# A change to a kernel

A Trainium2 kernel in raw Bass. Each change is traced through the code before it is run; then its result is given, and at the end why.

## The inputs

From the reference program:

~~~python
D_MODEL = 1024
BATCH = 1
SEQ = 256
DEPTH = 2
CHUNK = 64
Q_BLOCK = 128
HEAD_DIM = 64
NORM_EPS = 1e-6
NEG_INF = -1e30
MLA_HEADS = 6
MLA_NOPE = 64
MLA_ROPE = 32
MLA_V = 64
Q_LORA = 256
KV_LORA = 128
ROPE_THETA = 10000.0
SB_HEADS = 5
FOX_HEADS = 5
N_BRANCH = 3
PEER_HEADS = 8
N_KEYS = 128
N_EXPERTS = N_KEYS * N_KEYS
D_KEY = 256
HALF_KEY = D_KEY // 2
PEER_TOPK = 16
PEER_BLOCK = 128
SB_W = SB_HEADS * HEAD_DIM
FOX_W = FOX_HEADS * HEAD_DIM
MLA_OUT = MLA_HEADS * MLA_V
MLA_QK = MLA_NOPE + MLA_ROPE
IN_SPLITS = (Q_LORA, KV_LORA, MLA_ROPE, SB_W, SB_W, SB_W, FOX_W, FOX_W, FOX_W, FOX_HEADS, N_BRANCH * D_MODEL)
D_IN = sum(IN_SPLITS)
IN_OFFSETS = tuple(int(o) for o in np.cumsum(IN_SPLITS)[:-1])
kernel_name = 'hybrid_mla_stickbreak_fox_peer'
_drawn_inputs = setup_inputs
def setup_inputs(seed: int = 0) -> dict:
    key = jax.random.key(seed)
    ks = jax.random.split(key, 24)
    f32 = jnp.float32
    def w(k, shape, fan_in):
        return jax.random.normal(k, shape, f32) * (fan_in ** -0.5)
    def gain(k, shape):
        return 1.0 + 0.05 * jax.random.normal(k, shape, f32)
    L = DEPTH
    x = jax.random.normal(ks[0], (BATCH, SEQ, D_MODEL), f32)
    offs = jax.random.randint(ks[1], (BATCH, 1), 0, 64, dtype=jnp.int32) * CHUNK
    positions = (offs + jnp.arange(SEQ, dtype=jnp.int32)[None, :]).astype(jnp.int32)
    return {
        'x': x,
        'positions': positions,
        'norm1_g': gain(ks[2], (L, D_MODEL)),
        'w_in': w(ks[3], (L, D_MODEL, D_IN), D_MODEL),
        'mla_q_norm_g': gain(ks[4], (L, Q_LORA)),
        'w_uq': w(ks[5], (L, Q_LORA, MLA_HEADS * MLA_QK), Q_LORA),
        'mla_kv_norm_g': gain(ks[6], (L, KV_LORA)),
        'w_ukv': w(ks[7], (L, KV_LORA, MLA_HEADS * (MLA_NOPE + MLA_V)), KV_LORA),
        'fox_b_f': 3.0 + 1.0 * jax.random.normal(ks[8], (L, FOX_HEADS), f32),
        'w_o_mla': w(ks[9], (L, MLA_OUT, D_MODEL), MLA_OUT),
        'w_o_sb': w(ks[10], (L, SB_W, D_MODEL), SB_W),
        'w_o_fox': w(ks[11], (L, FOX_W, D_MODEL), FOX_W),
        'b_gate': 0.1 * jax.random.normal(ks[12], (L, N_BRANCH * D_MODEL), f32),
        'w_out': w(ks[13], (L, D_MODEL, D_MODEL), D_MODEL),
        'norm2_g': gain(ks[14], (L, D_MODEL)),
        'peer_w_q': w(ks[15], (L, D_MODEL, PEER_HEADS * D_KEY), D_MODEL),
        'peer_sub_keys': w(ks[16], (L, 2, N_KEYS, HALF_KEY), HALF_KEY),
        'peer_u': w(ks[17], (L, N_EXPERTS, D_MODEL), D_MODEL),
        'peer_v': w(ks[18], (L, N_EXPERTS, D_MODEL), PEER_HEADS),
        'final_norm_g': gain(ks[19], (D_MODEL,)),
    }
def setup_inputs(seed=0):
    import zlib
    import numpy as np
    out = dict(_drawn_inputs(seed))
    spreads = {}
    factors = {}
    for name, (base, spread) in spreads.items():
        noise = np.random.default_rng([zlib.crc32(name.encode()), seed]).standard_normal(out[name].shape)
        drawn = base * np.exp(spread * noise) if base else spread * noise
        out[name] = __import__('jax').numpy.asarray(drawn.astype(out[name].dtype))
    for name, factor in factors.items():
        out[name] = (out[name] * factor).astype(out[name].dtype)
    return out
~~~

## The kernel

This version passes the check below. Parts that the changes do not touch are left out, as marked.

~~~python
from contextlib import ExitStack
import numpy as np
import concourse.bass as bass
from concourse import mybir
F32 = mybir.dt.float32
F32R = mybir.dt.float32r
I32 = mybir.dt.int32
U32 = mybir.dt.uint32
ALU = mybir.AluOpType
ACT = mybir.ActivationFunctionType
AX = mybir.AxisListType
P = 128
D = 1024
KD = D // P
SEQ = 256
NT = SEQ // P
DEPTH = 2
CHUNK = 64
HD = 64
EPS = 1e-6
NEG = -1e30
LOWEST = -3.0e38
MH, MNOPE, MROPE, MV = 6, 64, 32, 64
MQK = MNOPE + MROPE
QL, KVL = 256, 128
SH, FH = 5, 5
PH, NK, HALF, TOPK = 8, 128, 128, 16
NEXP = NK * NK
W3 = SH * HD
GATES0 = QL + KVL + MROPE + 6 * W3 + FH
NG = 3 * D // P
SCALE_A = float(MQK) ** -0.5
SCALE_H = float(HD) ** -0.5
INV_SQRT2PI = float(1.0 / (2.0 * np.pi))
PI_IN = 3.1415925
TWO_PI = (6.28125, 0.0019350051879882812, 3.019915981956753e-07)
C_ID, C_IOTA, C_START, C_DSTART, C_I16, C_FREQ, C_END = 0, 128, 256, 272, 288, 304, 320
M_MLA, M_FOX, M_STRICT, M_TRIU, M_END = 0, 256, 512, 768, 1024
B_OF = [TOPK // (a + 1) for a in range(TOPK)]
STARTS = [sum(B_OF[:a]) for a in range(TOPK)]
NCAND = sum(B_OF)
SEGMENTS = [(0, 1, 16), (1, 1, 8), (2, 1, 5), (3, 1, 4), (4, 1, 3), (5, 3, 2), (8, 8, 1)]
JOBS = (
    [("cq", "w_in", 0, QL, KD, P, True), ("ckv", "w_in", QL, 256, KD, P, True)]
    + [("qs", "w_in", 416, W3, KD, P, False), ("ks", "w_in", 416 + W3, W3, KD, P, False)]
    + [("uq", "w_uq", 0, MH * MQK, 2, P, True), ("ukv", "w_ukv", 0, MH * (MNOPE + MV), 1, P, True)]
    + [("vs", "w_in", 416 + 2 * W3, W3, KD, P, True)]
    + [("qf", "w_in", 416 + 3 * W3, W3, KD, P, False), ("kf", "w_in", 416 + 4 * W3, W3, KD, P, False)]
    + [("vf", "w_in", 416 + 5 * W3, W3 + FH + 1, KD, P, True)]
    + [("gate", "w_in", GATES0 + 256 * n, 256, KD, P, False) for n in range(12)]
    + [(f"wo{br}", s, 512 * h, 512, 3, r, False) for h in range(2)
       for br, (s, r) in enumerate((("w_o_mla", P), ("w_o_sb", 64), ("w_o_fox", 64)))]
    + [("wout", "w_out", 256 * n, 256, KD, P, True) for n in range(4)]
    + [("wq", "peer_w_q", 256 * n, 256, KD, P, False) for n in range(8)]
)
NJ = len(JOBS)
J_GATE = [j for j, x in enumerate(JOBS) if x[0] == "gate"]
J_WO = J_GATE[-1] + 1
J_WOUT = J_WO + 6
J_WQ = J_WOUT + 4
SLOT = max(x[3] * x[4] for x in JOBS)
NRAW = 3
def groups_of(j):
    name, _, _, w, _, _, tokens = JOBS[j]
    if tokens:
        n = w // 2 if w > 512 or name == "uq" else w
        return [(tt, c, n) for tt in range(NT) for c in range(0, w, n)]
    return [(None, c, min(P, w - c)) for c in range(0, w, P)]
GROUPS = [groups_of(j) for j in range(NJ)]
FIRST = [sum(len(g) for g in GROUPS[:j]) for j in range(NJ + 1)]
NBANK = 3
HEADS = (MH, SH, FH)
UNITS = [(br, qt) for br in range(3) for qt in range(NT)]
def pt_batches(u):
    br, qt = UNITS[u]
    blocks = [(h, kt) for h in range(HEADS[br]) for kt in range(qt + 1)]
    return [blocks[n:n + 4] for n in range(0, len(blocks), 4)]
PT0 = [sum(len(pt_batches(v)) for v in range(u)) for u in range(len(UNITS) + 1)]
def g1(l, k): return l * KD + k
def g2(l, k): return (DEPTH + l) * KD + k
def gb(l, n): return 2 * DEPTH * KD + l * NG + n
def gq(l, k): return 2 * DEPTH * KD + DEPTH * NG + 2 * l + k
def gkv(l): return 2 * DEPTH * KD + DEPTH * NG + 2 * DEPTH + l
NVEC = gkv(DEPTH)
NU = len(UNITS)
PER_LAYER = {
# ... lines 87 to 100 left out
    "keyT": 1, "keyTc": 1, "sc": 8, "scc": NT,
    "ge": NT, "gexp": NT, "slot": NT, "slotT": NT, "slotTc": NT,
    "oh1": SEQ // 4, "oh2": SEQ // 4, "k2": SEQ // 4, "g": SEQ // 4, "gc": SEQ // 4,
    "ut": NK, "uhi": NK, "ulo": NK, "s": NK, "gelu": NK,
    "w": NK, "wsp": NK, "wl": NK, "vhi": NK, "vlo": NK, "v": NK, "xnew": 4,
}
def build(nc, t_in, out):
    ctx = ExitStack()
    base = -(-nc.sbuf_base // 64) * 64
    def at(name, shape, off, dt=F32):
        return nc.alloc_sbuf_tensor_at(name, shape, dt, offset=base + off)
    def sem(name):
        return ctx.enter_context(nc.semaphore(name))
    with ctx:
# ... lines 115 to 125 left out
        lf = st[:, 62:72].rearrange("p (t h) -> p t h", t=NT)
        nlf = st[:, 72:82].rearrange("p (t h) -> p t h", t=NT)
        cumq = st[:, 82:92].rearrange("p (t h) -> p t h", t=NT)
        bf = st[:, 92:92 + DEPTH * FH].rearrange("p (l h) -> p l h", l=DEPTH)
        S0 = 26880
        u_raw = [at(f"u_raw{i}", [P, D], S0 + 4096 * i) for i in range(2)]
        v_raw = [at(f"v_raw{i}", [P, D], S0 + 8192 + 4096 * i) for i in range(2)]
        u_hi = [at(f"u_hi{i}", [P, D], S0 + 16384 + 4096 * i, F32R) for i in range(2)]
        u_lo = [at(f"u_lo{i}", [P, D], S0 + 24576 + 4096 * i, F32R) for i in range(2)]
        v_hi = [at(f"v_hi{i}", [P, D], S0 + 32768 + 4096 * i, F32R) for i in range(2)]
        v_lo = [at(f"v_lo{i}", [P, D], S0 + 40960 + 4096 * i, F32R) for i in range(2)]
        wgt = at("wgt", [P, SEQ], S0 + 49152)
        w_hi = [at(f"w_hi{i}", [P, SEQ], S0 + 50176 + 1024 * i, F32R) for i in range(2)]
        w_lo = [at(f"w_lo{i}", [P, SEQ], S0 + 52224 + 1024 * i, F32R) for i in range(2)]
        G = at("G", [P, SEQ, NK], S0 + 54272)
        R0 = S0 + 16384
        sc = at("sc", [P, NT, 16 * NK], R0)
        slotT = at("slotT", [P, 3, SEQ], R0 + 16384)
        oh1 = [at(f"oh1_{i}", [P, 4, NK], R0 + 19456 + 2048 * i) for i in range(2)]
        oh2 = [at(f"oh2_{i}", [P, 4, NK], R0 + 23552 + 2048 * i) for i in range(2)]
        vtop = at("vtop", [P, 16, 16], R0 + 27648)
        itop = at("itop", [P, 16, 16], R0 + 28672, U32)
        itf = at("itf", [P, 16, 16], R0 + 29696)
        cand = at("cand", [P, PH, NCAND], R0 + 30720)
        slots = at("slots", [P, 3, P], R0 + 32320)
        selv = at("selv", [P, PH, 16], R0 + 33856)
        selp = at("selp", [P, PH, 16], R0 + 34368, U32)
        posf = at("posf", [P, P], R0 + 34880)
        sub = at("sub", [P, P], R0 + 35392)
        dtop = at("dtop", [P, PH, 16], R0 + 35904)
        key2 = [at(f"key2_{i}", [P, 4], R0 + 36480 + 32 * i) for i in range(2)]
        gsum = at("gsum", [P, 2, PH], R0 + 36416)
        M0 = S0
        A = at("A", [P, MH, SEQ], M0)
        B = at("B", [P, MH, SEQ], M0 + 6144)
        k_full = at("k_full", [P, NT, MH, MQK], M0 + 6144)
        rope_t = at("rope_t", [P, 4, MH, 16], M0)
        PT = at("PT", [P, 12, P], M0 + 12288)
        raw = [at(f"raw{i}", [P, SLOT], M0 + 18432 + 4 * SLOT * i) for i in range(NRAW)]
        WH0 = M0 + 18432 + 4 * SLOT * NRAW
        wb_hi = [at(f"wb_hi{i}", [P, SLOT], WH0 + 4 * SLOT * i, F32R) for i in range(2)]
        wb_lo = [at(f"wb_lo{i}", [P, SLOT], WH0 + 4 * SLOT * (2 + i), F32R) for i in range(2)]
        Q0 = WH0 + 16 * SLOT
        gates = at("gates", [P, NG, SEQ], Q0)
        xn = at("xn", [P, NT, D], Q0)
        keys = at("keys", [P, 2, P], Q0 + 8192)
        keysT = at("keysT", [P, 2, P], Q0 + 9216)
        C = at("C", [P, MH, SEQ], Q0 + 24576)
        q_tok = at("q_tok", [P, NT, MH * MQK], Q0 + 24576)
        yacc = at("yacc", [P, 4, SEQ], Q0 + 24576)
        ytmp = at("ytmp", [P, 2, SEQ], Q0 + 28672)
        cq = at("cq", [P, NT, QL], Q0 + 30720)
        ckv = at("ckv", [P, NT, KVL + MROPE], Q0 + 32768)
        v_s = at("v_s", [P, NT, W3], Q0 + 34048)
        v_f = at("v_f", [P, NT, W3 + FH + 1], Q0 + 36608)
        X0 = Q0 + 39232
        qT = at("qT", [P, 2, 3, SEQ], X0)
        kT = at("kT", [P, 2, 5, SEQ], X0 + 6144)
        v_m = at("v_m", [P, NT, MH * MV], X0 + 16384)
        mqk = at("mqk", [P, 2, MH, SEQ], X0 + 19456)
        y_hi = at("y_hi", [P, KD, SEQ], X0, F32R)
        y_lo = at("y_lo", [P, KD, SEQ], X0 + 8192, F32R)
        O0 = X0 + 31744
        o_hi = at("o_hi", [P, 3, 3, SEQ], O0, F32R)
        o_lo = at("o_lo", [P, 3, 3, SEQ], O0 + 9216, F32R)
        c_hi = at("c_hi", [P, 3, SEQ], O0, F32R)
        c_lo = at("c_lo", [P, 3, SEQ], O0 + 3072, F32R)
        pq = at("pq", [P, 2 * PH, SEQ], O0)
        masks = at("masks", [P, M_END], O0 + 18432)
        vecs = at("vecs", [P, P], M0)
        pos_i = at("pos_i", [P, NT], M0 + 512, I32)
        pos = at("pos", [P, NT], M0 + 544)
        ang = at("ang", [P, NT, 16], M0 + 576)
        turns_i = at("turns_i", [P, NT, 16], M0 + 704, I32)
        turns = at("turns", [P, NT, 16], M0 + 832)
        half_s = at("half_s", [P, NT, 16], M0 + 960)
        gain_f = at("gain_f", [P, D], M0 + 1088)
        y_out = at("y_out", [P, NT, D], M0 + 8192)
        ps = ctx.enter_context(nc.psum_tensor("ps", [P, 8, 512], F32))
        ps_score = ps[:, 3:6, :].rearrange("p b (h k) -> p (b h) k", k=SEQ)
        ps_norm = ps[:, 3:7, :].rearrange("p b (h k) -> p (b h) k", k=SEQ)
        ps_pt = ps[:, 6, :]
        ps_o = ps[:, 7, :].rearrange("p (h k) -> p h k", k=P)
        ps_ut = ps[:, 0:2, :].rearrange("p b n -> p (b n)")
        s_boot = sem("s_boot")
        s_bootT = sem("s_bootT")
        s_vecT = sem("s_vecT")
        s_ang = sem("s_ang")
        s_sin = sem("s_sin")
        s_trig = sem("s_trig")
        s_dve = sem("s_dve")
        s_act = sem("s_act")
        s_gain = sem("s_gain")
        s_fss = sem("s_fss")
        s_frt = sem("s_frt")
        s_fms = sem("s_fms")
        s_y = sem("s_y")
        s_out = sem("s_out")
        landed, total = [], [0] * NRAW
        for j in range(NJ):
            total[j % NRAW] += 16 * (2 if JOBS[j][5] < P else 1)
            landed.append(total[j % NRAW])
        sems = {n: sem(f"s_{n}") for n in PER_LAYER}
        for n, k in (("land", NRAW), ("free", NBANK), ("landu", 2), ("landv", 2)):
            sems[n] = [sem(f"s_{n}{i}") for i in range(k)]
        class Layer:
            def __init__(self, l):
                self.l = l
            def __getitem__(self, name):
                return sems[name]
            def had(self, name, i=0):
                if name == "land":
                    return self.l * total[i]
                if name == "free":
                    return self.l * ((FIRST[NJ] - i + NBANK - 1) // NBANK)
                return self.l * (16 * NK // 2 if name in ("landu", "landv") else PER_LAYER[name])
        L = [Layer(l) for l in range(DEPTH)]
        def chunk(buf, j):
            return buf[:, 0:JOBS[j][3] * JOBS[j][4]].rearrange("p (k n) -> p k n", k=JOBS[j][4])
        def parts(j):
            k, r = JOBS[j][4], JOBS[j][5]
            return [(P, 0, k)] if r == P else [(P, 0, k - 1), (r, k - 1, k)]
        block = ctx.enter_context(nc.Block())
        @block.sync
        def _(sp):
            sp.dma_start(x[:, :, :], t_in["x"][0].rearrange("(t p) d -> p t d", p=P)).then_inc(s_boot, 16)
            sp.dma_start(cst[:, :], t_in["consts"][:, 0:C_END]).then_inc(s_boot, 16)
            for t, r0, n in (("norm1_g", g1(0, 0), DEPTH * KD), ("norm2_g", g2(0, 0), DEPTH * KD),
                             ("b_gate", gb(0, 0), DEPTH * NG), ("mla_q_norm_g", gq(0, 0), DEPTH * 2),
                             ("mla_kv_norm_g", gkv(0), DEPTH)):
                sp.dma_start(vecs[r0:r0 + n, :], t_in[t].rearrange("l (k p) -> (l k) p", p=P)).then_inc(s_boot, 16)
            sp.dma_start(pos_i[:, :], t_in["positions"][0].rearrange("(t p) -> p t", p=P),
                         allow_slow_non_contiguous=True).then_inc(s_boot, 16)
            sp.dma_start(st[:, 92:92 + DEPTH * FH], t_in["fox_b_f"].rearrange("l h -> (l h)").partition_broadcast(P)).then_inc(s_boot, 16)
            for l in range(DEPTH):
                s = L[l]
                if l:
                    sp.wait_ge(L[l - 1]["xnew"], L[l - 1].had("xnew") + 4)
                sp.dma_start(masks[:, :], t_in["consts"][:, C_END:C_END + M_END]).then_inc(s["masks"], 16)
                for j, (name, src, c0, w, kt, last, _) in enumerate(JOBS):
                    if j >= NRAW:
                        sp.wait_ge(s["wlo"], s.had("wlo") + j - NRAW + 1)
                    if name == "wq" and JOBS[j - 1][0] == "wout":
                        sp.wait_ge(s["ylo"], s.had("ylo") + KD)
                        sp.dma_start(keys[:, :, :], t_in["peer_sub_keys"][l].rearrange("s n c -> n s c")).then_inc(s["keys"], 16)
                    for rows, k0, k1 in parts(j):
                        sp.dma_start(chunk(raw[j % NRAW], j)[0:rows, k0:k1, :],
                                     t_in[src][l, k0 * P:(k1 - 1) * P + rows, c0:c0 + w].rearrange(
                                         "(k p) n -> p k n", p=rows)).then_inc(s["land"][j % NRAW], 16)
                sp.wait_ge(s["ylo"], s.had("ylo") + KD)
                def load_block(b, i):
                    sp.dma_start(u_raw[i][:, :], t_in["peer_u"][l, bass.ds(b * P, P), :]).then_inc(s["landu"][i], 16)
                def load_v(b, i):
                    sp.dma_start(v_raw[i][:, :], t_in["peer_v"][l, bass.ds(b * P, P), :]).then_inc(s["landv"][i], 16)
                for i in range(2):
                    load_block(i, i)
                    load_v(i, i)
                with sp.Fori(1, NK // 2) as n:
                    for i in range(2):
                        sp.wait_ge(s["ut"], s.had("ut") + 2 * n + (i - 1))
                        load_block(2 * n + i, i)
                        sp.wait_ge(s["vlo"], s.had("vlo") + 2 * n + (i - 1))
                        load_v(2 * n + i, i)
            sp.wait_ge(L[-1]["v"], L[-1].had("v") + NK)
            sp.dma_start(gain_f[:, :], t_in["final_norm_g"].partition_broadcast(P)).then_inc(s_gain, 16)
            for tt in range(NT):
                sp.wait_ge(s_y, tt + 1)
                sp.dma_start(out[0, tt * P:(tt + 1) * P, :], y_out[:, tt, :]).then_inc(s_out, 16)
            sp.wait_ge(s_out, 16 * NT)
        @block.gpsimd
        def _(pool):
            for l in range(DEPTH):
                s = L[l]
                if l:
                    pool.wait_ge(L[l - 1]["xnew"], L[l - 1].had("xnew") + 4)
                pool.memset(kT[HD:P, :, 0:4:2, :], 0.0).then_inc(s["kz"], 1)
                pool.memset(kT[0:HD, :, 1:4:2, :], 0.0).then_inc(s["kz"], 1)
                for tt in range(NT):
                    pool.wait_ge(s["slotTc"], s.had("slotTc") + tt + 1)
                    first = tt * 32
                    def one_hot(g, i, t0, reuse):
                        if reuse:
                            pool.wait_ge(s["g"], s.had("g") + g - 1)
                        pool.tensor_copy(key2[i][:, :], slotT[:, 1, bass.ds(t0, 4)]).then_inc(s["k2"], 1)
                        pool.wait_ge(s["k2"], s.had("k2") + g + 1)
                        for t in range(4):
                            ins = pool.tensor_scalar(oh2[i][:, t, :], iota, key2[i][:, t:t + 1], None, ALU.is_equal)
                        ins.then_inc(s["oh2"], 1)
                    for i in range(2):
                        one_hot(first + i, i, (first + i) * 4, tt > 0)
                    with pool.Fori(1, 16) as n:
                        for i in range(2):
                            one_hot(2 * n + (first + i), i, 8 * n + (first + i) * 4, True)
        @block.scalar
        def _(act):
            count = [0]
            def link(ins):
                count[0] += 1
                ins.then_inc(s_act, 1)
                act.wait_ge(s_act, count[0])
            act.wait_ge(s_bootT, 1)
            act.activation(vecT[:, 0:NVEC], ps[:, 0, 0:NVEC], ACT.Copy).then_inc(s_vecT, 1)
            act.wait_ge(s_ang, 1)
            act.activation(trig[:, :, 1, :], ang[:, :, :], ACT.Sin).then_inc(s_sin, 1)
            act.activation(half_s[:, :, :], ang[:, :, :], ACT.Sin, scale=0.5).then_inc(s_sin, 1)
            for l in range(DEPTH):
                s = L[l]
                def split_hi(j):
                    act.wait_ge(s["land"][j % NRAW], s.had("land", j % NRAW) + landed[j])
                    if j >= 2:
                        act.wait_ge(s["pj"], s.had("pj") + FIRST[j - 1])
                    ps_ = parts(j)
                    for rows, k0, k1 in ps_:
                        ins = act.activation(chunk(wb_hi[j % 2], j)[0:rows, k0:k1, :],
                                             chunk(raw[j % NRAW], j)[0:rows, k0:k1, :], ACT.Copy)
                    ins.then_inc(s["whi"], 1)
                def evac(j, n):
                    name = JOBS[j][0]
                    g = FIRST[j] + n
                    _, c0, rows = GROUPS[j][n]
                    act.wait_ge(s["pj"], s.had("pj") + g + 1)
                    src = ps[0:rows, g % NBANK, 0:SEQ]
                    if name == "wq":
                        ins = act.activation(pq[:, 2 * (j - J_WQ) + n, :], src, ACT.Copy)
                    elif name in ("qs", "qf"):
                        ins = act.activation(qT[0:rows, int(name == "qf"), n, :], src, ACT.Copy,
                                             scale=SCALE_H if name == "qs" else 1.0)
                    else:
                        for r in range(0, rows, HD):
                            ins = act.activation(kT[r:r + HD, int(name == "kf"), 2 * n + r // HD, :],
                                                 ps[r:r + HD, g % NBANK, 0:SEQ], ACT.Copy)
                    ins.then_inc(s["free"][g % NBANK], 1)
                def evacuated(j):
                    for g in range(FIRST[j + 1] - NBANK, FIRST[j + 1]):
                        act.wait_ge(s["free"][g % NBANK], s.had("free", g % NBANK) + g // NBANK + 1)
                def norm_act(which, gain):
                    if which == 0 and l:
                        act.wait_ge(L[l - 1]["xnew"], L[l - 1].had("xnew") + 4)
                    if which == 0 and l == 0:
                        act.wait_ge(s_boot, 16 * 9)
                    if which == 1:
                        evacuated(J_WQ - 1)
                    for tt in range(NT):
                        act.activation(xn[:, tt, :], x[:, tt, :], ACT.Square,
                                       accum_out=ssq[:, tt:tt + 1]).then_inc(s["ss"], 1)
                    act.wait_ge(s["ms"], s.had("ms") + which + 1)
                    act.activation(rms[:, 0:NT], msq[:, 0:NT], ACT.Sqrt).then_inc(s["rt"], 1)
                    for k in range(KD):
                        if k % 2 == 0:
                            act.wait_ge(s["xT"], s.had("xT") + (which * KD + k) // 2 + 1)
                        act.activation(h_hi[:, k, :], ps_norm[:, k, :], ACT.Copy,
                                       scale=vecT[:, gain(l, k):gain(l, k) + 1]).then_inc(s["hhi"], 1)
                def softmax_act(u):
                    br, qt = UNITS[u]
                    H, N = HEADS[br], P * (qt + 1)
                    if br == 1:
                        act.wait_ge(s["score"], s.had("score") + u + 1)
                        act.wait_ge(s["pt"], s.had("pt") + PT0[u])
                        z = ps_score[:, 0:H, 0:N]
                        link(act.activation(A[:, 0:H, 0:N], z, ACT.Abs))
                        link(act.activation(A[:, 0:H, 0:N], A[:, 0:H, 0:N], ACT.Exp, scale=-1.0))
                        act.activation(A[:, 0:H, 0:N], A[:, 0:H, 0:N], ACT.Ln, bias=1.0).then_inc(s["ab"], 1)
                        act.wait_ge(s["sb_w"], s.had("sb_w") + qt + 1)
                        for h in range(H):
                            ins = act.activation(A[:, h, 0:N], B[:, h, 0:N], ACT.Exp, bias=ntot[:, h:h + 1])
                        ins.then_inc(s["ex"], 1)
                        return
                    act.wait_ge(s["pmax"], s.had("pmax") + (u + 1 if br == 0 else u - 1))
                    for h in range(H):
                        ins = act.activation(A[:, h, 0:N], A[:, h, 0:N], ACT.Exp, bias=nmx[:, h:h + 1],
                                             scale=SCALE_A if br == 0 else SCALE_H,
                                             accum_out=esum[:, h:h + 1])
                    ins.then_inc(s["pexp"], 1)
                def pv_act(u):
                    br, qt = UNITS[u]
                    H = HEADS[br]
                    if u:
                        act.wait_ge(s["pv"], s.had("pv") + u)
                    at_ = 0
                    for n, batch in enumerate(pt_batches(u)):
                        act.wait_ge(s["pt"], s.had("pt") + PT0[u] + n + 1)
                        m = len(batch)
                        act.activation(PT[:, at_:at_ + m, :], ps_pt[:, 0:m * P].rearrange("p (m k) -> p m k", k=P),
                                       ACT.Copy).then_inc(s["ptc"], 1)
                        at_ += m
                    act.wait_ge(s["pv"], s.had("pv") + u + 1)
                    cols = slice(qt * P, (qt + 1) * P)
                    if H % 2 == 0:
                        ins = act.activation(o_hi[:, br, :, cols], ps_o[:, 0:3, :], ACT.Copy)
                    else:
                        act.activation(o_hi[:, br, 0:2, cols], ps_o[:, 0:2, :], ACT.Copy)
                        ins = act.activation(o_hi[0:64, br, 2, cols], ps_o[0:64, 2, :], ACT.Copy)
                    ins.then_inc(s["ohi"], 1)
                norm_act(0, g1)
                for j in range(3):
                    split_hi(j)
                evacuated(1)
                for tt in range(NT):
                    act.activation(C[:, tt, :], cq[:, tt, :], ACT.Square, accum_out=ssq[:, 2 * tt:2 * tt + 1])
                    ins = act.activation(C[:, 2 + tt, 0:KVL], ckv[:, tt, 0:KVL], ACT.Square,
                                         accum_out=ssq[:, 2 * tt + 1:2 * tt + 2])
                ins.then_inc(s["cms"], 1)
                act.wait_ge(s["cms"], s.had("cms") + 2)
                act.activation(rms[:, 0:4], msq[:, 0:4], ACT.Sqrt).then_inc(s["crt"], 1)
                split_hi(3)
                for n in range(3):
                    evac(2, n)
                act.wait_ge(s["cT"], s.had("cT") + 1)
                for k in range(3):
                    c = gq(l, k) if k < 2 else gkv(l)
                    act.activation(c_hi[:, k, :], ps_norm[:, k, :], ACT.Copy, scale=vecT[:, c:c + 1]).then_inc(s["chi"], 1)
                split_hi(4)
                for n in range(3):
                    evac(3, n)
                split_hi(5)
                split_hi(6)
                split_hi(7)
                for n in range(6):
                    act.wait_ge(s["mT"], s.had("mT") + n + 1)
                    act.activation(mqk[0:MQK, n // 3, 2 * (n % 3):2 * (n % 3) + 2, :],
                                   ps_score[0:MQK, 2 * (n % 3):2 * (n % 3) + 2, :], ACT.Copy).then_inc(s["mTc"], 1)
                split_hi(8)
                for n in range(3):
                    evac(7, n)
                split_hi(9)
                for n in range(3):
                    evac(8, n)
                split_hi(10)
                act.wait_ge(s["fz"], s.had("fz") + 1)
                act.activation(lf[:, :, :], nlf[:, :, :], ACT.Exp, scale=1.0).then_inc(s["fe"], 1)
                act.wait_ge(s["fe"], s.had("fe") + 1)
                act.activation(lf[:, :, :], lf[:, :, :], ACT.Ln, bias=1.0).then_inc(s["fe"], 1)
                for u in range(len(UNITS)):
                    split_hi(10 + 2 * u + 1)
                    softmax_act(u)
                    split_hi(10 + 2 * u + 2)
                    pv_act(u)
                evacuated(J_WO - 1)
                for br in range(3):
                    act.activation(gates[:, 8 * br:8 * br + 8, :], gates[:, 8 * br:8 * br + 8, :],
                                   ACT.Sigmoid).then_inc(s["sig"], 1)
                for j in range(J_WO + 1, J_WO + 6):
                    split_hi(j)
                    if j == J_WO + 3:
                        for n in range(4):
                            act.wait_ge(s["yacc"], s.had("yacc") + n + 1)
                            act.activation(y_hi[:, n, :], yacc[:, n, :], ACT.Copy).then_inc(s["yhi"], 1)
                split_hi(J_WOUT)
                for n in range(4):
                    act.wait_ge(s["yacc"], s.had("yacc") + 4 + n + 1)
                    act.activation(y_hi[:, 4 + n, :], yacc[:, n, :], ACT.Copy).then_inc(s["yhi"], 1)
                for j in range(J_WOUT + 1, J_WQ + 1):
                    split_hi(j)
                norm_act(1, g2)
                act.wait_ge(s["keyT"], s.had("keyT") + 1)
                act.activation(keysT[:, :, :], ps_o[:, 0:2, :], ACT.Copy).then_inc(s["keyTc"], 1)
                for j in range(J_WQ, NJ):
                    if j + 1 < NJ:
                        split_hi(j + 1)
                    for n in range(2):
                        evac(j, n)
                for tt in range(NT):
                    for b in range(4):
                        act.wait_ge(s["sc"], s.had("sc") + 4 * tt + b + 1)
                        ins = act.activation(sc[:, tt, 512 * b:512 * b + 512], ps[:, 4 * tt + b, :], ACT.Copy)
                    ins.then_inc(s["scc"], 1)
                for tt in range(NT):
                    act.wait_ge(s["ge"], s.had("ge") + tt + 1)
                    act.activation(selv[:, :, :], selv[:, :, :], ACT.Exp).then_inc(s["gexp"], 1)
                    act.wait_ge(s["slotT"], s.had("slotT") + tt + 1)
                    act.activation(slotT[:, :, tt * P:tt * P + P],
                                   ps[:, 2, 0:3 * P].rearrange("p (n t) -> p n t", n=3), ACT.Copy).then_inc(s["slotTc"], 1)
                with act.Fori(0, 32) as n:
                    for i in range(2):
                        act.wait_ge(s["g"], s.had("g") + 2 * n + (i + 1))
                        act.activation(G[:, bass.ds(8 * n + 4 * i, 4), :],
                                       ps[:, i, :].rearrange("p (t k) -> p t k", t=4), ACT.Copy).then_inc(s["gc"], 1)
                def u_split(c, i):
                    act.wait_ge(s["ut"], s.had("ut") + c + 1)
                    act.activation(u_hi[i][:, :], ps_ut, ACT.Copy).then_inc(s["uhi"], 1)
                def cycle(c, i, first=False, last=False, n=None):
                    if not last:
                        if not (first and i == 0):
                            act.wait_ge(s["s"], s.had("s") + c)
                        u_split(c + 1, 1 - i)
                    act.wait_ge(s["landv"][i], s.had("landv", i) + 16 * n + 16)
                    if not first:
                        act.wait_ge(s["v"], s.had("v") + c - 1)
                    act.activation(v_hi[i][:, :], v_raw[i][:, :], ACT.Copy).then_inc(s["vhi"], 1)
                    act.wait_ge(s["s"], s.had("s") + c + 1)
                    if not (first and i == 0):
                        act.wait_ge(s["wl"], s.had("wl") + c)
                    act.activation(wgt[:, :], ps[:, 2 + i, 0:SEQ], ACT.Gelu).then_inc(s["gelu"], 1)
                    act.wait_ge(s["w"], s.had("w") + c + 1)
                    act.activation(w_hi[i][:, :], wgt[:, :], ACT.Copy).then_inc(s["wsp"], 1)
                u_split(0, 0)
                cycle(0, 0, first=True, n=0)
                cycle(1, 1, first=True, n=0)
                with act.Fori(1, NK // 2 - 1) as n:
                    for i in range(2):
                        cycle(2 * n + i, i, n=n)
                cycle(NK - 2, 0, n=NK // 2 - 1)
                cycle(NK - 1, 1, last=True, n=NK // 2 - 1)
            act.wait_ge(L[-1]["xnew"], L[-1].had("xnew") + 4)
            for tt in range(NT):
# ... lines 531 to 534 left out
        def _(pe):
# ... lines 536 to 538 left out
            def three(out_, a_hi, a_lo, b_hi, b_lo, start, stop):
                pe.matmul(out_, a_hi, b_hi, start=start, stop=False)
                pe.matmul(out_, a_hi, b_lo, start=False, stop=False)
                return pe.matmul(out_, a_lo, b_hi, start=False, stop=stop)
            for l in range(DEPTH):
                s = L[l]
                def project(j, a_hi, a_lo, ready=None):
# ... lines 546 to 548 left out
                    for n, (tt, c0, m) in enumerate(GROUPS[j]):
                        g = FIRST[j] + n
                        b = g % NBANK
                        if g >= NBANK:
                            pe.wait_ge(s["free"][b], s.had("free", b) + g // NBANK)
                        if ready is not None and n == 0 and not isinstance(ready, str):
                            pe.wait_ge(*ready)
                        for k in range(kt):
# ... lines 557 to 570 left out
                def norm_pe(which):
                    pe.wait_ge(s["xn"], s.had("xn") + which + 1)
                    for k in range(KD):
                        for tt in range(NT):
                            mm = pe.transpose(ps_norm[:, k, tt * P:tt * P + P], xn[:, tt, k * P:k * P + P], ident)
                        if k % 2:
                            mm.then_inc(s["xT"], 1)
                def scores(u):
                    br, qt = UNITS[u]
                    N = P * (qt + 1)
# ... lines 581 to 587 left out
                    for h in range(HEADS[br]):
                        o = ps_score[:, h, 0:N]
                        if br == 0:
                            mm = pe.matmul(o, mqk[0:MQK, 0, h, q], mqk[0:MQK, 1, h, 0:N], start=True, stop=True)
                            continue
                        r = P if h < 4 else HD
                        mm = pe.matmul(o, qT[0:r, br - 1, h // 2, q], kT[0:r, br - 1, h, 0:N], start=True, stop=br == 1)
                        if br == 2:
                            mm = pe.matmul(o, nlf[:, 0, h:h + 1].to_broadcast([P, P]),
                                           masks[:, M_TRIU:M_TRIU + N], start=False, stop=qt == 0)
                            if qt == 1:
                                mm = pe.matmul(ps_score[:, h, P:N], nlf[:, 1, h:h + 1].to_broadcast([P, P]),
                                               masks[:, M_TRIU:M_TRIU + P], start=False, stop=True)
                    mm.then_inc(s["score"], 1)
                def pv(u):
                    br, qt = UNITS[u]
                    H = HEADS[br]
# ... lines 605 to 647 left out
                pe.wait_ge(s["lf"], s.had("lf") + 1)
                pe.matmul(ps[:, 7, 0:FH], masks[:, M_TRIU:M_TRIU + P], lf[:, 0, :], start=True, stop=True)
                pe.matmul(ps[:, 7, 8:8 + FH], masks[:, M_TRIU + P:M_TRIU + 2 * P], lf[:, 0, :], start=True, stop=False)
                pe.matmul(ps[:, 7, 8:8 + FH], masks[:, M_TRIU:M_TRIU + P], lf[:, 1, :], start=False,
                          stop=True).then_inc(s["cum"], 1)
                pe.wait_ge(s["cumc"], s.had("cumc") + 1)
                for u in range(len(UNITS)):
# ... lines 655 to 673 left out
                for tt in range(NT):
                    for b in range(4):
                        for i in range(4):
                            n = 4 * b + i
                            mm = pe.matmul(ps[:, 4 * tt + b, i * P:i * P + P], pq[:, n, tt * P:tt * P + P],
                                           keysT[:, n % 2, :], start=True, stop=True)
                        mm.then_inc(s["sc"], 1)
                for tt in range(NT):
# ... lines 682 to 686 left out
                    for n in range(3):
                        mm = pe.transpose(ps[:, 2, n * P:n * P + P], slots[:, n, :], ident)
                    mm.then_inc(s["slotT"], 1)
                def weights(g, i, reuse):
                    pe.wait_ge(s["oh1"], s.had("oh1") + g + 1)
                    pe.wait_ge(s["oh2"], s.had("oh2") + g + 1)
                    if reuse:
                        pe.wait_ge(s["gc"], s.had("gc") + g - 1)
                    for t in range(4):
                        mm = pe.matmul(ps[:, i, t * P:t * P + P], oh2[i][:, t, :], oh1[i][:, t, :],
                                       start=True, stop=True)
                    mm.then_inc(s["g"], 1)
                weights(0, 0, False)
                weights(1, 1, False)
                with pe.Fori(1, 32) as n:
                    for i in range(2):
                        weights(2 * n + i, i, True)
                def transpose_block(c, i, n):
                    pe.wait_ge(s["landu"][i], s.had("landu", i) + 16 * n + 16)
                    for k in range(KD):
                        mm = pe.transpose(ps_ut[:, k * P:k * P + P], u_raw[i][:, k * P:k * P + P], ident)
                    mm.then_inc(s["ut"], 1)
                def activations(c, i, first=False):
                    pe.wait_ge(s["ulo"], s.had("ulo") + c + 1)
                    if not first:
                        pe.wait_ge(s["gelu"], s.had("gelu") + c - 1)
                    for k in range(KD):
                        e = slice(k * P, k * P + P)
                        mm = three(ps[:, 2 + i, 0:SEQ], u_hi[i][:, e], u_lo[i][:, e], h_hi[:, k, :], h_lo[:, k, :],
                                   k == 0, k == KD - 1)
                    mm.then_inc(s["s"], 1)
                def combine(c, i, start=False, stop=False):
                    pe.wait_ge(s["wl"], s.had("wl") + c + 1)
                    for tt in range(NT):
                        t = slice(tt * P, tt * P + P)
                        for hf in range(2):
                            o, d = ps[:, 4 + 2 * tt + hf, :], slice(512 * hf, 512 * hf + 512)
                            pe.matmul(o, w_hi[i][:, t], v_hi[i][:, d], start=start, stop=False)
                            pe.matmul(o, w_hi[i][:, t], v_lo[i][:, d], start=False, stop=False)
                        for hf in range(2):
                            o, d = ps[:, 4 + 2 * tt + hf, :], slice(512 * hf, 512 * hf + 512)
                            mm = pe.matmul(o, w_lo[i][:, t], v_hi[i][:, d], start=False, stop=stop)
                    mm.then_inc(s["v"], 1)
                pe.wait_ge(s["gc"], s.had("gc") + 64)
                transpose_block(0, 0, 0)
                pe.wait_ge(s["ulo"], s.had("ulo") + 1)
                transpose_block(1, 1, 0)
                activations(0, 0, first=True)
                pe.wait_ge(s["ulo"], s.had("ulo") + 2)
                transpose_block(2, 0, 1)
                activations(1, 1, first=True)
                combine(0, 0, start=True)
                with pe.Fori(1, NK // 2 - 1) as n:
                    for i in range(2):
                        c = 2 * n + i
# ... lines 742 to 751 left out
                combine(c, 0)
                combine(c + 1, 1, stop=True)
        @block.vector
        def _(dve):
            count = [0]
            def link(ins):
                count[0] += 1
                ins.then_inc(s_dve, 1)
                dve.wait_ge(s_dve, count[0])
# ... lines 761 to 774 left out
            for l in range(DEPTH):
                s = L[l]
                def split_lo(j):
                    dve.wait_ge(s["whi"], s.had("whi") + j + 1)
                    for rows, k0, k1 in parts(j):
                        ins = dve.tensor_tensor(chunk(wb_lo[j % 2], j)[0:rows, k0:k1, :],
                                                chunk(raw[j % NRAW], j)[0:rows, k0:k1, :],
                                                chunk(wb_hi[j % 2], j)[0:rows, k0:k1, :].bitcast(F32), ALU.subtract)
                    ins.then_inc(s["wlo"], 1)
# ... lines 784 to 798 left out
                def group(j, n):
                    g = FIRST[j] + n
                    dve.wait_ge(s["pj"], s.had("pj") + g + 1)
                    return g % NBANK
                def evac_tokens(j, dst):
                    for n, (tt, c0, m) in enumerate(GROUPS[j]):
                        b = group(j, n)
                        w = min(m, dst.shape[-1])
                        ins = dve.tensor_copy(dst[:, tt, c0:c0 + w], ps[:, b, 0:w])
                        ins.then_inc(s["free"][b], 1)
                    return ins
                def written(j):
                    for g in range(max(FIRST[j], FIRST[j + 1] - NBANK), FIRST[j + 1]):
                        dve.wait_ge(s["free"][g % NBANK], s.had("free", g % NBANK) + g // NBANK + 1)
                def evac_gates(j):
                    for n in range(2):
                        b = group(j, n)
                        k = 2 * (j - J_GATE[0]) + n
                        c = gb(l, k)
                        dve.tensor_scalar(gates[:, k, :], ps[:, b, 0:SEQ], vecT[:, c:c + 1], None,
                                          ALU.add).then_inc(s["free"][b], 1)
                def rotate(src, dst, tt, heads):
                    w = MROPE // 2
                    cos = trig[:, tt, 0, :].unsqueeze(1).to_broadcast([P, heads, w])
                    sin = trig[:, tt, 1, :].unsqueeze(1).to_broadcast([P, heads, w])
                    r = [rope_t[:, n, 0:heads, :] for n in range(4)]
                    dve.tensor_tensor(r[0], src[:, :, 0:w], cos, ALU.mult)
                    dve.tensor_tensor(r[1], src[:, :, w:2 * w], sin, ALU.mult)
                    dve.tensor_tensor(r[2], src[:, :, 0:w], sin, ALU.mult)
                    link(dve.tensor_tensor(r[3], src[:, :, w:2 * w], cos, ALU.mult))
                    dve.tensor_tensor(dst[:, :, 0:w], r[0], r[1], ALU.subtract)
                    link(dve.tensor_tensor(dst[:, :, w:2 * w], r[2], r[3], ALU.add))
                def softmax_dve(u, part):
                    br, qt = UNITS[u]
                    H, N = HEADS[br], P * (qt + 1)
# ... lines 834 to 876 left out
                def pv_dve(u):
                    br, qt = UNITS[u]
                    cols = slice(qt * P, (qt + 1) * P)
                    dve.wait_ge(s["ohi"], s.had("ohi") + u + 1)
                    pieces = [(P, 0, 3)] if HEADS[br] % 2 == 0 else [(P, 0, 2), (64, 2, 3)]
                    for r, a, b in pieces:
                        ins = dve.tensor_tensor(o_lo[0:r, br, a:b, cols], ps_o[0:r, a:b, :],
                                                o_hi[0:r, br, a:b, cols].bitcast(F32), ALU.subtract)
                    ins.then_inc(s["olo"], 1)
# ... lines 886 to 991 left out
                for tt in range(NT):
# ... lines 993 to 1035 left out
                    def bc(c0):
                        return cst[:, c0:c0 + 16].unsqueeze(1).to_broadcast([P, P, 16])
                    def keys16(t):
                        return t.unsqueeze(2).to_broadcast([P, PH, 16, 16])
# ... lines 1040 to 1044 left out
                    if tt:
                        dve.wait_ge(s["slotT"], s.had("slotT") + tt)
                    link(dve.tensor_reduce(slots[:, 0, :], tmp, AX.X, ALU.add))
                    link(dve.tensor_tensor(tmp, steps, bc(C_START), ALU.is_ge))
# ... lines 1049 to 1057 left out
                    dve.tensor_tensor(slots[:, 2, :].rearrange("p (h k) -> p h k", h=PH), selv[:, :, :],
                                      gsum[:, 1, :].unsqueeze(2).to_broadcast([P, PH, 16]),
                                      ALU.mult).then_inc(s["slot"], 1)
                def one_hot(g, i, t0, reuse):
                    if reuse:
                        dve.wait_ge(s["g"], s.had("g") + g - 1)
                    for t in range(4):
                        ins = dve.tensor_scalar(oh1[i][:, t, :], iota, slotT[:, 0, bass.ds(t0 + t, 1)],
                                                slotT[:, 2, bass.ds(t0 + t, 1)], ALU.is_equal, ALU.mult)
                    ins.then_inc(s["oh1"], 1)
                dve.wait_ge(s["slotTc"], s.had("slotTc") + NT)
                one_hot(0, 0, 0, False)
                one_hot(1, 1, 4, False)
                with dve.Fori(1, 32) as n:
                    for i in range(2):
                        one_hot(2 * n + i, i, 8 * n + 4 * i, True)
                def u_split(c, i):
                    dve.wait_ge(s["uhi"], s.had("uhi") + c + 1)
                    dve.tensor_tensor(u_lo[i][:, :], ps_ut, u_hi[i][:, :].bitcast(F32), ALU.subtract)\
                       .then_inc(s["ulo"], 1)
                def cycle(c, i, last=False):
                    if not last:
                        u_split(c + 1, 1 - i)
                    dve.wait_ge(s["vhi"], s.had("vhi") + c + 1)
                    dve.tensor_tensor(v_lo[i][:, :], v_raw[i][:, :], v_hi[i][:, :].bitcast(F32), ALU.subtract)\
                       .then_inc(s["vlo"], 1)
                    dve.wait_ge(s["gelu"], s.had("gelu") + c + 1)
                    w1 = wgt[:, :].unsqueeze(2)
                    dve.tensor_tensor(w1, w1, G[:, :, bass.ds(c, 1)], ALU.mult).then_inc(s["w"], 1)
                    dve.wait_ge(s["wsp"], s.had("wsp") + c + 1)
                    dve.tensor_tensor(w_lo[i][:, :], wgt[:, :], w_hi[i][:, :].bitcast(F32), ALU.subtract)\
                       .then_inc(s["wl"], 1)
                u_split(0, 0)
                cycle(0, 0)
                cycle(1, 1)
                with dve.Fori(1, NK // 2 - 1) as n:
                    for i in range(2):
                        cycle(2 * n + i, i)
                cycle(NK - 2, 0)
                cycle(NK - 1, 1, last=True)
                dve.wait_ge(s["v"], s.had("v") + NK)
                for tt in range(NT):
# ... lines 1100 to 1127 left out
_INS = ["x", "positions", "norm1_g", "w_in", "mla_q_norm_g", "w_uq", "mla_kv_norm_g", "w_ukv", "fox_b_f",
        "w_o_mla", "w_o_sb", "w_o_fox", "b_gate", "w_out", "norm2_g", "peer_w_q", "peer_sub_keys",
        "peer_u", "peer_v", "final_norm_g"]
def kernel(**inputs):
    import concourse.bacc as bacc
    from concourse.bass_utils import run_bass_kernel_spmd
    nc = bacc.Bacc("TRN2", target_bir_lowering=False, num_devices=1)
    arrays, t_in = {}, {}
    for name in _INS + ["consts"]:
        a = constants() if name == "consts" else np.ascontiguousarray(inputs[name])
        arrays[f"in_{name}"] = a
        t_in[name] = nc.dram_tensor(f"in_{name}", a.shape, mybir.dt.from_np(a.dtype), kind="ExternalInput").ap()
    out = nc.dram_tensor("out_y", (1, SEQ, D), F32, kind="ExternalOutput").ap()
# ... lines 1141 to 1144 left out
~~~

## The check

Each version is built for the chip and then run in the instruction-level simulator with its race detector on. The run must end, and the outputs must be finite and agree with the reference within bounds. A version can fail by a data race, a semaphore race, a deadlock, NaN or inf, wrong values, a read of memory that it has not written, or a refusal by the build. The simulator fills memory that was never written with NaN and refuses most reads of bytes that still belong to an earlier tile.

## Change 1, to the kernel above

~~~diff
--- before.py
+++ after.py
@@ -303,19 +303,27 @@
                 for tt in range(NT):
                     pool.wait_ge(s["slotTc"], s.had("slotTc") + tt + 1)
                     first = tt * 32
-                    def one_hot(g, i, t0, reuse):
+                    def take_keys(g, i):
+                        pool.tensor_copy(key2[i][:, :], slotT[:, 1, bass.ds(4 * g, 4)]).then_inc(s["k2"], 1)
+                    def one_hot(g, i, reuse=True, more=True):
                         if reuse:
                             pool.wait_ge(s["g"], s.had("g") + g - 1)
-                        pool.tensor_copy(key2[i][:, :], slotT[:, 1, bass.ds(t0, 4)]).then_inc(s["k2"], 1)
                         pool.wait_ge(s["k2"], s.had("k2") + g + 1)
+                        if more:
+                            if not isinstance(g, int) or g > 0:
+                                pool.wait_ge(s["oh2"], s.had("oh2") + g)
+                            take_keys(g + 1, 1 - i)
                         for t in range(4):
                             ins = pool.tensor_scalar(oh2[i][:, t, :], iota, key2[i][:, t:t + 1], None, ALU.is_equal)
                         ins.then_inc(s["oh2"], 1)
+                    take_keys(first, 0)
                     for i in range(2):
-                        one_hot(first + i, i, (first + i) * 4, tt > 0)
-                    with pool.Fori(1, 16) as n:
+                        one_hot(first + i, i, reuse=tt > 0)
+                    with pool.Fori(1, 15) as n:
                         for i in range(2):
-                            one_hot(2 * n + (first + i), i, 8 * n + (first + i) * 4, True)
+                            one_hot(2 * n + (first + i), i)
+                    one_hot(first + 30, 0)
+                    one_hot(first + 31, 1, more=False)
         @block.scalar
         def _(act):
             count = [0]
~~~

### Trace

1. Hunks, in order.
- `one_hot` on Pool loses its `t0` argument. A new `take_keys(g, i)` copies `slotT[:, 1, 4g:4g+4]` to `key2[i]` and increments `k2`.
- `one_hot(g, i, reuse, more)` waits for `g` and `k2`. If `more`, it waits `oh2 >= g` (not at literal g = 0), calls `take_keys(g + 1, 1 - i)`, and then issues four `tensor_scalar` into `oh2[i]`.
- Each `tt` opens with `take_keys(first, 0)`, and then two peeled `one_hot`.
- The loop becomes `Fori(1, 15)`, and groups `first + 30` and `first + 31` are peeled at the end.

2. Does every group run once with the right parity? For tt = 0, groups 0 and 1 are peeled. The loop gives n = 1 to 14: n = 1 gives 2 and 3, n = 7 gives 14 and 15, n = 14 gives 28 and 29. Groups 30 (i = 0) and 31 (i = 1) follow. For tt = 1, first = 32, so 32 to 63. Group g uses slot g mod 2 because first is even. That matches `weights(2 * n + i, i, True)` on PE.

3. Do the `k2` counts match `"k2": SEQ // 4`, which is 64? Each tt gives one opening copy and 31 copies from groups with `more=True`, so 32 per tt and 64 per layer. Group 0 waits for 1 after take 0. Group 1 waits for 2, incremented by take 1 inside group 0. Group 15 waits for 16, from the take inside 14. Group 31 waits for 32, from the take inside 30. Take 32 then opens tt = 1, and group 32 waits for 33. In layer 1 `s.had("k2")` is 64. Only one key copy is outstanding at each wait, so no other increment can meet it.

4. Can the early copy read `slotT` columns that have not been written? Take g reads columns 4g to 4g + 3. In tt = 0 the largest is take 31, columns 124 to 127, within `slotT[:, :, 0:128]`, which `slotTc >= 1` guards. Take 32 reads 128 to 131 after `slotTc >= 2`. Group 31 has `more=False`, so nothing crosses early. Group 63 does not take 64, so no column beyond 255 is read.

5. Are the expressions legal? `4 * g` with g = `2 * n + (first + i) + 1` is a product of a sum. `load_block(2 * n + i, i)` already forms `b * P` from such a sum. `isinstance(g, int)` is false in the loop, so the wait is emitted there. Key copy operands are SBUF F32, shape [128, 4], as before; GpSimd touches no PSUM.

6. Is each key copy's data visible to its reader? `tensor_scalar(oh2[i][:, t, :], iota, key2[i][:, t:t + 1], ...)` for g stands after the wait `k2 >= g + 1`. In group 1, `key2[1]` is complete. The intervening copy, take 2, goes to `key2[0]`, not to the buffer being read. The read after write closes for all 64 groups.

7. Does a key copy overwrite keys still in use within one tt? Take g + 1 writes `key2[1 - i]`, last read by group g - 1. The wait is `oh2 >= g`, and the g-th increment hangs on the fourth `tensor_scalar` of group g - 1. Group 1: take 2 to `key2[0]` waits for `oh2 >= 1`, so group 0 has finished. Group 15: take 16 waits for 15, so group 14 has finished. Group 30: take 31 to `key2[1]` waits for 30, so group 29 has finished. Group 0's take 1 has no such wait, but in layer 0 there is no earlier reader and in layer 1 Pool waits for `xnew` first. Closed inside each half.

8. What about the opening copy of tt = 1? The sequence on Pool is:
- group 30: `oh2 >= 30`, take 31, four reads of `key2[0]`, increment of `oh2` to 31;
- group 31: `g >= 30`, `k2 >= 32`, no `oh2` wait because `more=False`, four reads of `key2[1]`;
- `slotTc >= 2`;
- `take_keys(32, 0)`: write of `key2[0]`.

The wait needed would be `oh2 >= 31`. The bound `g >= 30` is completed by `weights(29)`, which waited for `oh2 >= 30`, so group 30 is not covered. `k2 >= 32` is met by take 31, issued before group 30's reads. `slotTc` needs checking next.

9. Could `slotTc >= 2` cover group 30? ACT increments it after `slotT`, which PE increments after transposing `slots`, before any `weights`. DVE's own `one_hot` starts only after `slotTc >= NT`. Pool group 2 needs `g >= 1`, hence `oh1 >= 1`, hence both `slotTc` increments. So `slotTc >= 2` was already true long before group 30 and orders nothing. In the old code the copy of group 32 stood after `g >= 31`, completed by `weights(30)`, which had waited for `oh2 >= 31`. The move put the copy ahead of that wait.

10. Does queue order alone hold the pair apart? The Trainium skill's GPSIMD reference says completion does not hold back the next Pool instruction, but that each core finishes its share of N before N + 1, and a stale read arises when another core wrote the partitions. Here both accesses of a partition belong to the same core. On silicon the old keys would be read before being overwritten, so values would stay right. For the check, however, no semaphore connects the four reads of group 30 with the write of take 32; only queue position does. How its detector treats a same-engine write after read is not printed.

11. Does the code tell how such pairs are treated? In the slot computation `link(dve.tensor_reduce(slots[:, 0, :], tmp, AX.X, ALU.add))` is followed by an overwrite of `tmp`, and the link separates only that read from that write. The changed code itself pays for `oh2 >= g` in every other case of the same pair. This leans toward the wait being required, without proving it.

12. Remaining places. Writes of `oh2[i]` by group g: the wait `g >= g - 1` still precedes the `tensor_scalar`; group 32 waits for `g >= 31`. In group 32 take 33 writes `key2[1]` after `oh2 >= 32`, covering group 31. No deadlock: each own-queue wait refers to work issued earlier, and `g >= g - 1` needs only `oh2` up to g - 1. `u_hi` and `w_lo`, which reuse these bytes, are written after `gc >= 64`, hence after all one-hots. The left-out parts of norm_dve, top16 and the tt loop do not touch Pool's queue.

13. Weighing. Counts, parity, indices and values hold, and no hang appears. One pair per layer is ordered by no semaphore: reads of `key2[0]` by group 30 and the write by `take_keys(32, 0)`. It is present on every schedule. If the detector demands completion between same-engine accesses, the forecast is a data race on `key2[0]`; if it accepts Pool's order for a write after read, the version passes. The first is slightly more likely.

Verdict before the run: it fails with a data race (chance of passing: 42 in 100).

### Result

The version failed with a data race.

~~~text
RaceCondition: Single-core race (core 0)
WRITE(key2_0_90) without proper synchronization with prior op READ(key2_0_90) which is Pool instruction #160, but this WRITE is only synchronized with Pool instructions through #159.
Prior Instruction I-478 :  PL TensorScalarPtr out=[dt.float32@oh2_0_78_set:[[512, 128], [1, 128]]] in=[dt.float32@cst_52_set+128:[[320, 128], [1, 128]], dt.float32@key2_0_90_set:[[4, 128], [1, 1]]] op0=AluOpType.is_equal reverse0=False op1=AluOpType.bypass reverse1=False apply_transpose=False is_tensor_scalar_addr=False is_scalar_tensor_tensor=False is_tensor_tensor_scan=False negate_second_output=False 
Current Instruction I-489 :  PL TensorCopy wait:S[s_slotTc]>=2 out=[dt.float32@key2_0_90_set:[[4, 128], [1, 4]]] in=[dt.float32@slotT_75_set+384:[[768, 128], [1, 4]]]  update:S[s_k2]++1
~~~

## Trying a fix

Step 8 found it: I-478, #160, is group 30's first read of `key2[0]`; #159 fits take 31, reached through `k2 >= 32`; I-489 is `take_keys(32, 0)`. Group 31, whose `more=False` skips the wait, must also wait for `oh2 >= 31`, covering all four reads.

~~~diff
--- before.py
+++ after.py
@@ -310,7 +310,7 @@
                             pool.wait_ge(s["g"], s.had("g") + g - 1)
                         pool.wait_ge(s["k2"], s.had("k2") + g + 1)
+                        if not isinstance(g, int) or g > 0:
+                            pool.wait_ge(s["oh2"], s.had("oh2") + g)
                         if more:
-                            if not isinstance(g, int) or g > 0:
-                                pool.wait_ge(s["oh2"], s.had("oh2") + g)
                             take_keys(g + 1, 1 - i)
                         for t in range(4):
~~~

Group 31 now waits for `oh2 >= 31`, so `take_keys(32, 0)` follows all four reads of group 30. Exactly 31 increments are issued before that wait, so none is uncounted and no deadlock arises; group 63 gains the same wait for 63. The counts of `k2` and `oh2` stay at 64. Group 32 already waits for `oh2 >= 32` before take 33. The remaining risk is a second fault hidden behind the first, which seems small. Chance of passing: 92 in 100.

The patched version passed the check.

The run confirms that the wait in group 31 removes the reported race; the patched version was not run on a chip. It cures the fault under the checker's rule and keeps the early copies. It gives up group 31's freedom to start its compares before group 30's have completed. The same wait in group 63 guards no key copy, so there it is more order than needed. The wait did not have to stand in group 31: a wait for `oh2` >= 32 just before `take_keys(32, 0)` would also follow all four reads. No other printed place needs mending.

## Why change 1 failed

The rule, which comes from the message, is that a Pool write must be ordered by proper synchronization after an earlier Pool read of the same bytes has completed. Before the change `g` >= 31 supplied that order for the copy of group 32.

On a chip (not run), all operands start at partition 0. The Trainium skill's GPSIMD reference has each core finish its share before starting the next instruction, so the same core reads the old keys first: only the checker objects.

The trace in hindsight. The forecast was right, and by the true cause. Step 8 decided it, and step 9 removed `slotTc` as cover.

Steps 10 and 11 left the detector's treatment of a same-engine write after read as a guess; the message settles that it demands synchronization. Step 11 is false in "in every other case of the same pair": in layer 1, take 0 and take 1 overwrite keys read in layer 0 without an `oh2` wait, and `xnew` orders them, as step 7 says for take 1.

Step 12 is false for `u_hi` in "`u_hi` and `w_lo`, which reuse these bytes". `oh2` spans S0 + 39936 to 44032, which `v_hi[1]` and `v_lo[0]` overlap, and `key2` lies within `w_lo[0]`. `u_hi` spans S0 + 16384 to 24576 and touches neither. The order behind `gc` >= 64 still holds, since ACT's first `u_split` precedes its `v_hi` writes.

To carry over. When a buffer refill is moved ahead of its old wait and the loop is split into halves, check the first refill of the next half against the last readers of that slot, because the last iteration of the previous half may skip the wait that would cover them.
